# A change to a kernel

A Trainium2 kernel in raw Bass. Each change is traced through the code before it is run; then its result is given, and at the end why.

## The inputs

From the reference program:

~~~python
D_MODEL = 2048
BATCH = 1
SEQ = 256
DEPTH = 1
MEM_LEN = 256
HEAD_DIM = 128
D_MIX = D_MODEL
N_MOBA_HEADS = D_MIX // 2 // HEAD_DIM
MOBA_WIDTH = N_MOBA_HEADS * HEAD_DIM
N_MEM_HEADS = 4
MEM_WIDTH = N_MEM_HEADS * HEAD_DIM
POOL_WIDTH = D_MIX - MOBA_WIDTH - MEM_WIDTH
POOL_WINDOWS = (2, 4, 8, 16)
N_POOL_GROUPS = len(POOL_WINDOWS)
POOL_GROUP_DIM = POOL_WIDTH // N_POOL_GROUPS
MOBA_BLOCK = 256
MOBA_TOPK = 3
QUERY_CHUNK = 32
EPS = 1e-6
IN_SIZES = (MOBA_WIDTH, MOBA_WIDTH, MOBA_WIDTH, MOBA_WIDTH,
            POOL_WIDTH, POOL_WIDTH,
            MEM_WIDTH, MEM_WIDTH)
D_IN = sum(IN_SIZES)
IN_OFFSETS = [int(o) for o in np.cumsum(IN_SIZES)[:-1]]
kernel_name = "hybrid_moba_pool_memory_layer"
_drawn_inputs = setup_inputs
def setup_inputs(seed: int = 0) -> dict:
    key = jax.random.key(seed)
    ks = jax.random.split(key, 11)
    f32 = jnp.float32
    x = jax.random.normal(ks[0], (BATCH, SEQ, D_MODEL), f32)
    mem = jax.random.normal(ks[1], (BATCH, MEM_LEN, D_MODEL), f32)
    norm_g = 1.0 + 0.02 * jax.random.normal(ks[2], (DEPTH, D_MODEL), f32)
    mem_norm_g = 1.0 + 0.02 * jax.random.normal(ks[3], (DEPTH, D_MODEL), f32)
    w_in = jax.random.normal(ks[4], (DEPTH, D_MODEL, D_IN), f32) * D_MODEL ** -0.5
    w_mem_kv = jax.random.normal(ks[5], (DEPTH, D_MODEL, 2 * MEM_WIDTH), f32) * D_MODEL ** -0.5
    w_pool = jax.random.normal(ks[6], (DEPTH, N_POOL_GROUPS, POOL_GROUP_DIM, POOL_GROUP_DIM), f32) * POOL_GROUP_DIM ** -0.5
    pool_scale = 1.0 + 0.1 * jax.random.normal(ks[7], (DEPTH, POOL_WIDTH), f32)
    w_out = jax.random.normal(ks[8], (DEPTH, D_MIX, D_MODEL), f32) * D_MIX ** -0.5
    final_norm_g = 1.0 + 0.02 * jax.random.normal(ks[9], (D_MODEL,), f32)
    return {"x": x, "mem": mem, "norm_g": norm_g, "mem_norm_g": mem_norm_g,
            "w_in": w_in, "w_mem_kv": w_mem_kv, "w_pool": w_pool,
            "pool_scale": pool_scale, "w_out": w_out, "final_norm_g": final_norm_g}
def setup_inputs(seed=0):
    import zlib
    import numpy as np
    out = dict(_drawn_inputs(seed))
    spreads = {}
    factors = {'norm_g': 7.001, 'mem_norm_g': 8.0, 'final_norm_g': 2.789}
    for name, (base, spread) in spreads.items():
        noise = np.random.default_rng([zlib.crc32(name.encode()), seed]).standard_normal(out[name].shape)
        drawn = base * np.exp(spread * noise) if base else spread * noise
        out[name] = __import__('jax').numpy.asarray(drawn.astype(out[name].dtype))
    for name, factor in factors.items():
        out[name] = (out[name] * factor).astype(out[name].dtype)
    return out
~~~

## The kernel

This version passes the check below. Parts that the changes do not touch are left out, as marked.

~~~python
from contextlib import ExitStack
import concourse.bass as bass
from concourse import mybir
F32 = mybir.dt.float32
F32R = mybir.dt.float32r
ALU = mybir.AluOpType
ACT = mybir.ActivationFunctionType
AX = mybir.AxisListType
P = 128
D = 2048
S = 256
M = 256
HD = 128
KT = D // P
COLS = 512
NF = COLS // P
TH = S // P
EPS = 1e-6
SCALE = HD ** -0.5
WINDOWS = (2, 4, 8, 16)
PAD = WINDOWS[-1] // 2
MASKED = -3.0e38
TPP = 2
PPG = KT // TPP
RAW = 8
SPLIT = 4
(MK, MV, Q0, Q1, K0, K1, V0, V1, GA0, GA1, U, GP, QM, GM, OUT0) = range(15)
GROUPS = OUT0 + D // COLS
LAST = GROUPS - 1
PIECES = GROUPS * PPG
TOKENS_ON_ROWS = (MV, V0, V1)
CAUSAL_JOBS = {V1: 0, GA0: 1}
MEM_JOB = GM
JOBS = (V1, GA0, GM)
BRANCHES = (V1, GA0, GP, GM)
GATES = (GA0, GA1, GP, GM)
def build(nc, x, mem, norm_g, mem_norm_g, w_in, w_mem_kv, w_pool, pool_scale, w_out, final_g, out):
    with ExitStack() as ctx:
        def sb(name, shape, dt=F32, stack=ctx):
            return stack.enter_context(nc.sbuf_tensor(name, shape, dt))
        def sem(name):
            return ctx.enter_context(nc.semaphore(name))
# ... lines 43 to 45 left out
        early = ExitStack()
        xT = sb("xT", [P, KT, 2, S], F32R, early)
        early.close()
        w_end = sb("w_end", [P, PPG - SPLIT, 2, TPP, COLS], F32R)
        early = ExitStack()
        mem_nat = sb("mem_nat", [P, TH, D], F32, early)
        x_nat = sb("x_nat", [P, TH, D], F32, early)
# ... lines 53 to 55 left out
        memT = sb("memT", [P, KT, 2, S], F32R, early)
# ... lines 57 to 61 left out
        x_res = sb("x_res", [P, TH, D])
# ... lines 63 to 67 left out
        mkT = sb("mkT", [P, NF, S])
        mv = sb("mv", [P, TH, COLS])
# ... lines 70 to 77 left out
        early.close()
        early = ExitStack()
        squares = sb("squares", [P, D], F32, early)
        end_scaled = sb("end_scaled", [P, TH, COLS], F32, early)
        early.close()
        probs_end = sb("probs_end", [P, 2 * NF, 2 * S])
        att = sb("att", [P, 2, NF, S])
        part_b = sb("part_b", [P, NF, S])
        gate = sb("gate", [P, NF, S])
        ident = sb("ident", [P, P])
        mask = sb("mask", [P, P])
        rows = sb("rows", [2 * KT + NF, P])
        cols = sb("cols", [P, 2 * KT + NF])
        wp = sb("wp", [P, NF, P])
        inv_cnt = sb("inv_cnt", [P, NF, WINDOWS[-1]])
# ... lines 93 to 97 left out
        rstd_in = sb("rstd_in", [P, 2, TH])
        ssq = sb("ssq", [P, TH, D // COLS])
        sst = sb("sst", [P, TH])
        ms = sb("ms", [P, TH])
        rstd = sb("rstd", [P, TH])
        power = sb("power", [P, 2])
        ps = ctx.enter_context(nc.psum_tensor("ps", [P, 8, 512], F32))
        landed = [sem(f"landed{i}") for i in range(RAW)]
        rows_landed = sem("rows_landed")
        wp_landed = sem("wp_landed")
        mem_landed = [sem(f"mem_landed{i}") for i in range(TH)]
        x_landed = [sem(f"x_landed{i}") for i in range(TH)]
        fg_landed = sem("fg_landed")
        res_landed = sem("res_landed")
        hi_done = sem("hi_done")
        lo_done = sem("lo_done")
        piece_used = sem("piece_used")
        consts_ready = sem("consts_ready")
        pool_self = sem("pool_self")
        rows_turned = sem("rows_turned")
        cols_ready = sem("cols_ready")
        squared = sem("squared")
        ms_ready = sem("ms_ready")
        rstd_ready = sem("rstd_ready")
        scaled = sem("scaled")
        turned = sem("turned")
        turned_hi = sem("turned_hi")
        turned_lo = sem("turned_lo")
        part_b_ready = sem("part_b_ready")
        evacuated = sem("evacuated")
# ... lines 128 to 134 left out
        att_ready = sem("att_ready")
        pads_zero = sem("pads_zero")
        pooled_ready = sem("pooled_ready")
        mixed = sem("mixed")
        gate_exp = sem("gate_exp")
        y_ready = sem("y_ready")
        y_hi = sem("y_hi")
        y_lo = sem("y_lo")
        summed = sem("summed")
        sq_done = sem("sq_done")
        weighted = sem("weighted")
        half_used = sem("half_used")
        ms2_ready = sem("ms2_ready")
        rstd2_ready = sem("rstd2_ready")
        finished_dve = sem("finished_dve")
        finished_act = sem("finished_act")
        stored = sem("stored")
        dve_self = sem("dve_self")
        def pieces_of(w):
            return w.rearrange("(a t p) (g c) -> g a p t c", t=TPP, p=P, c=COLS)
        kv_dram, in_dram, out_w_dram = pieces_of(w_mem_kv[0]), pieces_of(w_in[0]), pieces_of(w_out[0])
        mem_dram = mem[0].rearrange("(h p) d -> h p d", p=P)
        x_dram = x[0].rearrange("(h p) d -> h p d", p=P)
        out_dram = out[0].rearrange("(h p) d -> h p d", p=P)
        def bank0(g):
            return 4 * (g % 2)
        def halves_of(n):
            if n >= LAST * PPG + SPLIT:
                e = n - LAST * PPG - SPLIT
                return w_end[:, e, 0], w_end[:, e, 1]
            return w_hi[:, n % SPLIT], w_lo[:, n % SPLIT]
        block = ctx.enter_context(nc.Block())
        @block.sync
        def _(sp):
            for h in range(TH):
                sp.dma_start(mem_nat[:, h], mem_dram[h]).then_inc(mem_landed[h], 16)
            for a in range(PPG):
                sp.dma_start(w_raw[:, a], kv_dram[0, a]).then_inc(landed[a], 16)
                if a == 3:
                    for h in range(TH):
                        sp.dma_start(x_nat[:, h], x_dram[h]).then_inc(x_landed[h], 16)
            for a in range(PPG):
                sp.wait_ge(lo_done, a + 1)
                sp.dma_start(w_raw[:, a], kv_dram[1, a]).then_inc(landed[a], 16)
# ... lines 179 to 186 left out
                    sp.dma_start(w_raw[:, a], out_w_dram[bass.ds(g, 1), a].rearrange("g p t c -> p (g t) c")
                                 ).then_inc(landed[a], 16)
            for h in range(TH):
                sp.wait_ge(finished_dve, h + 1)
                sp.dma_start(out_dram[h, :, 0:D // 2], x_res[:, h, 0:D // 2]).then_inc(stored, 16)
                sp.wait_ge(finished_act, 2 * (h + 1))
                sp.dma_start(out_dram[h, :, D // 2:D - COLS],
                             x_res[:, h, D // 2:D - COLS]).then_inc(stored, 16)
                sp.dma_start(out_dram[h, :, D - COLS:], end_scaled[:, h]).then_inc(stored, 16)
            sp.wait_ge(stored, 16 * 3 * TH)
        @block.gpsimd
        def _(pool):
            pool.memset(ident[:, :], 0.0).then_inc(pool_self, 1)
            pool.memset(mask[:, :], 0.0).then_inc(pool_self, 1)
            pool.memset(power[:, :], -0.5).then_inc(consts_ready, 1)
            pool.wait_ge(pool_self, 2)
            pool.affine_select(out=ident[:, :], in_=ident[:, :], compare_op=ALU.not_equal, fill=1.0, base=0,
                               pattern=[[-1, P]], channel_multiplier=1).then_inc(consts_ready, 1)
            pool.affine_select(out=mask[:, :], in_=mask[:, :], compare_op=ALU.is_ge, fill=MASKED, base=0,
# ... lines 206 to 211 left out
            for i in range(2):
                pool.wait_ge(ms_ready, i + 1)
                pool.tensor_tensor(rstd_in[:, i], ms_in[:, i], power[:, :], ALU.pow).then_inc(rstd_ready, 1)
            pool.wait_ge(pv_done, 4)
            for buf in (u_pad, sum_a, sum_b):
                pool.memset(buf[:, :, 0:PAD], 0.0).then_inc(pads_zero, 1)
            pool.wait_ge(fg_landed, 16)
            for g in range(OUT0, LAST):
                c = (g - OUT0) * COLS
                pool.wait_ge(sq_done, TH * (g - OUT0 + 1))
# ... lines 222 to 227 left out
        @block.tensor
        def _(pe):
            def turn_input(nat, i, kts, bank):
                for n, kt in enumerate(kts):
                    for h in range(TH):
                        c = (n % 2) * S + h * P
                        t = pe.transpose(ps[:, bank + n // 2, c:c + P], nat[:, h, kt * P:(kt + 1) * P], ident[:, :])
                    if n % 2:
                        t.then_inc(turned, 1)
            def rows_are_features(n, moving):
                hi, lo = halves_of(n)
# ... lines 239 to 260 left out
            def scores(g, pair):
                for f in range(2 * pair, 2 * pair + 2):
                    b = bank0(g + 1) + f
                    if g == MEM_JOB:
                        for h in range(TH):
                            m = pe.matmul(ps[:, b, h * M:(h + 1) * M], qmT[:, f, h * P:(h + 1) * P], mkT[:, f, :],
                                          start=True, stop=True)
                    else:
# ... lines 269 to 297 left out
                                      start=False, stop=True)
                m.then_inc(pv_done, 1)
            pe.wait_ge(rows_landed, 48)
            pe.wait_ge(consts_ready, 3)
            pe.transpose(ps[:, 4, 0:2 * KT + NF], rows[:, :], ident[0:2 * KT + NF, 0:2 * KT + NF]).then_inc(rows_turned, 1)
            pe.wait_ge(scaled, 2)
            turn_input(mem_nat, 0, range(0, 8), 0)
            pe.wait_ge(cols_ready, 1)
            turn_input(mem_nat, 0, range(8, 16), 4)
            for n in range(PIECES):
                g, a = divmod(n, PPG)
                if a == 0 and 2 <= g < OUT0 + 2:
# ... lines 310 to 314 left out
                if a == 0 and g == Q0:
                    pe.wait_ge(turned_lo, KT)
                if g == MK:
                    pe.wait_ge(turned_lo, a + 1 if a else 4)
                if g == MV and a == 0:
                    pe.wait_ge(turned_lo, KT // 2)
                if g >= OUT0 and a % 2 == 0:
                    pe.wait_ge(y_lo, min(a // 2 + 1, len(GATES)))
                pe.wait_ge(lo_done, n + 1)
# ... lines 324 to 330 left out
                    rows_are_tokens(n, memT if g == MV else xT).then_inc(piece_used, 1)
                else:
                    rows_are_features(n, memT if g == MK else xT)
                if g == MV and a in (1, 3):
                    if a == 1:
                        pe.wait_ge(evacuated, MK + 1)
                        pe.wait_ge(scaled, 4)
                    else:
                        pe.wait_ge(turned_lo, KT // 2 + 4)
                    turn_input(x_nat, 1, range(4 * (a - 1), 4 * (a - 1) + 8), 0)
# ... lines 341 to 355 left out
                    for i in range(NF):
                        m = pe.matmul(ps[:, bank0(g + 1) + i, 0:S], wp[:, i, :], u_pad[:, i, PAD:], start=True, stop=True)
                    m.then_inc(mixed, 1)
                if g == QM and a == 0:
                    pass
            for a in range(PPG):
                m = rows_are_tokens(LAST * PPG + a, yT, range(1, 2))
            m.then_inc(half_used, 1)
        @block.scalar
        def _(act):
            def split_hi(n):
                act.wait_ge(landed[n % RAW], 16 * (n // RAW + 1))
                if SPLIT <= n < LAST * PPG + SPLIT:
                    act.wait_ge(piece_used, n - SPLIT + 1)
                elif n == LAST * PPG + SPLIT:
                    act.wait_ge(piece_used, GM * PPG + PPG)
                act.activation(halves_of(n)[0], w_raw[:, n % RAW], ACT.Copy).then_inc(hi_done, 1)
            def square_input(nat, i, h, landed_sem):
                act.wait_ge(landed_sem, 16)
                if 2 * i + h:
                    act.wait_ge(squared, 2 * i + h)
                act.activation(squares[:, :], nat[:, h, :], ACT.Square,
                               accum_out=ssq_in[:, i, h:h + 1]).then_inc(squared, 1)
            def turned_to_hi(dst, i, b, bank):
                act.wait_ge(turned, KT // 2 * i + b + 1)
                for kt in (2 * b, 2 * b + 1):
                    gain = (KT if i == 0 else 0) + kt
                    m = act.activation(dst[:, kt, 0], ps[:, bank + b % 4, kt % 2 * S:(kt % 2 + 1) * S], ACT.Copy,
                                       scale=cols[:, gain:gain + 1])
                m.then_inc(turned_hi, 1)
# ... lines 386 to 395 left out
            def copy_probsT(g, pair):
                j = 2 * JOBS.index(g) + pair
                act.wait_ge(probs_turned, j + 1)
                w = 2 * S if g == MEM_JOB else S + P
                b = bank0(g + 1) + 2 * pair
                dst = probs_end[:, NF + 2 * pair:NF + 2 * pair + 2] if g == MEM_JOB else probsT[:, 2 * pair:2 * pair + 2]
                act.activation(dst[:, :, 0:w], ps[:, b:b + 2, 0:w], ACT.Copy).then_inc(probsT_ready, 1)
            def copy_att(g, pair):
                j = JOBS.index(g)
                act.wait_ge(pv_done, 2 * j + pair + 1)
                if g == MEM_JOB:
                    act.wait_ge(y_ready, 2)
                b = bank0(g + 1) + 2 * pair
                act.activation(att[:, min(j, 1), 2 * pair:2 * pair + 2], ps[:, b:b + 2, 0:S],
                               ACT.Copy).then_inc(att_ready, 1)
            act.dma_start(rows[0:KT, :], norm_g.rearrange("a (r c) -> (a r) c", c=P)).then_inc(rows_landed, 16)
            act.dma_start(rows[KT:2 * KT, :], mem_norm_g.rearrange("a (r c) -> (a r) c", c=P)).then_inc(rows_landed, 16)
            act.dma_start(rows[2 * KT:, :], pool_scale.rearrange("a (r c) -> (a r) c", c=P)).then_inc(rows_landed, 16)
            act.dma_start(wp[:, :, :], w_pool[0].rearrange("g c d -> c g d")).then_inc(wp_landed, 16)
            for h in range(TH):
                square_input(mem_nat, 0, h, mem_landed[h])
            split_hi(0)
            act.wait_ge(cols_ready, 1)
            for b in range(KT // 2):
                turned_to_hi(memT, 0, b, 4 * (b // 4))
                if b in (1, 3, 5):
                    split_hi(b // 2 + 1)
            for n in range(PIECES):
                g, a = divmod(n, PPG)
                if a == PPG - 1 and g < OUT0 and g not in TOKENS_ON_ROWS:
                    act.wait_ge(piece_used, n + 1)
                    if g >= 1:
                        act.wait_ge(evacuated, g)
                    if g - 1 in GATES:
                        act.wait_ge(y_ready, GATES.index(g - 1) + 1)
                    act.activation(part_b[:, :, :], ps[:, bank0(g):bank0(g) + NF, S:2 * S], ACT.Copy,
                                   scale=SCALE if g in (Q0, Q1, QM) else 1.0).then_inc(part_b_ready, 1)
                if n + SPLIT < PIECES:
                    split_hi(n + SPLIT)
                if g == MK and a in (2, 3):
                    square_input(x_nat, 1, a - 2, x_landed[a - 2])
                if g == MV and a in (1, 3):
                    for b in range(2 * (a - 1), 2 * (a - 1) + 4):
                        turned_to_hi(xT, 1, b, 0)
# ... lines 440 to 455 left out
                                  ).then_inc(fg_landed, 16)
                if g == GP and a == 4:
                    act.wait_ge(mixed, 1)
                    act.wait_ge(y_ready, 1)
                    for i in range(NF):
                        m = act.activation(att[:, 0, i], ps[:, bank0(g + 1) + i, 0:S], ACT.Copy,
                                           scale=cols[:, 2 * KT + i:2 * KT + i + 1])
                        if i % 2:
                            m.then_inc(att_ready, 1)
                if g - 1 in GATES:
                    i = GATES.index(g - 1)
                    if a == 1:
                        act.wait_ge(evacuated, g)
                        act.activation(part_b[:, :, :], gate[:, :, :], ACT.Exp, scale=-1.0).then_inc(gate_exp, 1)
                    if a == 3:
                        act.wait_ge(y_ready, i + 1)
                        act.activation(yT[:, NF * i:NF * (i + 1), 0], gate[:, :, :], ACT.Copy).then_inc(y_hi, 1)
                if OUT0 <= g < LAST and a == PPG - 1:
                    c = (g - OUT0) * COLS
# ... lines 475 to 479 left out
            for h in range(TH):
                act.wait_ge(summed, LAST - OUT0 + h + 1)
                act.wait_ge(sq_done, TH * (LAST - OUT0) + h)
                act.activation(squares[:, 0:COLS], x_res[:, h, D - COLS:], ACT.Square,
                               accum_out=ssq[:, h, LAST - OUT0:]).then_inc(sq_done, 1)
                act.wait_ge(rstd2_ready, h + 1)
                act.wait_ge(weighted, TH * (LAST - OUT0))
                act.activation(end_scaled[:, h], end_scaled[:, h], ACT.Copy, scale=rstd[:, h:h + 1]).then_inc(finished_act, 1)
                act.activation(x_res[:, h, D // 2:D - COLS], x_res[:, h, D // 2:D - COLS], ACT.Copy,
                               scale=rstd[:, h:h + 1]).then_inc(finished_act, 1)
        @block.vector
        def _(dve):
            steps = [0]
            def settle(ins):
                steps[0] += 1
                ins.then_inc(dve_self, 1)
                dve.wait_ge(dve_self, steps[0])
            def split_lo(n):
                hi, lo = halves_of(n)
                dve.wait_ge(hi_done, n + 1)
                dve.tensor_tensor(lo, w_raw[:, n % RAW], hi.bitcast(F32), ALU.subtract).then_inc(lo_done, 1)
            def rms_input(nat, i):
                dve.wait_ge(squared, 2 * i + 2)
                dve.tensor_scalar(ms_in[:, i], ssq_in[:, i], 1.0 / D, EPS, ALU.mult, ALU.add).then_inc(ms_ready, 1)
                dve.wait_ge(rstd_ready, i + 1)
                for h in range(TH):
                    dve.tensor_scalar(nat[:, h, :], nat[:, h, :], rstd_in[:, i, h:h + 1], None,
                                      ALU.mult).then_inc(scaled, 1)
            def turned_to_lo(dst, i, b, bank):
                dve.wait_ge(turned_hi, KT // 2 * i + b + 1)
                for kt in (2 * b, 2 * b + 1):
                    gain = (KT if i == 0 else 0) + kt
                    m = dve.scalar_tensor_tensor(out=dst[:, kt, 1], in0=ps[:, bank + b % 4, kt % 2 * S:(kt % 2 + 1) * S],
                                                 scalar=cols[:, gain:gain + 1], in1=dst[:, kt, 0].bitcast(F32),
                                                 op0=ALU.mult, op1=ALU.subtract)
                m.then_inc(turned_lo, 1)
            def evacuate(g):
                if g in TOKENS_ON_ROWS:
                    dst = {MV: mv[:, :, :], V0: v[:, :, 0:COLS], V1: v[:, :, COLS:]}[g]
                    dve.tensor_copy(dst, ps[:, bank0(g):bank0(g) + TH, :]).then_inc(evacuated, 1)
                    return
                dst = {MK: mkT, QM: qmT, Q0: qT[:, 0:NF], Q1: qT[:, NF:], K0: kT[:, 0:NF], K1: kT[:, NF:],
# ... lines 522 to 554 left out
            def pool_windows():
                dve.wait_ge(evacuated, U + 1)
                dve.wait_ge(pads_zero, 3)
                dve.wait_ge(consts_ready, 3 + NF)
                src = u_pad
                for i in range(NF):
                    dst, sh = (sum_a, sum_b)[i % 2], 1 << i
# ... lines 562 to 571 left out
                                             in1=u_pad[:, i, rest], op0=ALU.mult, op1=ALU.subtract
                                             ).then_inc(pooled_ready, 1)
            dve.wait_ge(rows_turned, 1)
            dve.tensor_copy(cols[:, :], ps[:, 4, 0:2 * KT + NF]).then_inc(cols_ready, 1)
            rms_input(mem_nat, 0)
            split_lo(0)
            for b in range(KT // 2):
                turned_to_lo(memT, 0, b, 4 * (b // 4))
                if b in (1, 3, 5):
                    split_lo(b // 2 + 1)
            for n in range(PIECES):
                g, a = divmod(n, PPG)
                if a == PPG - 1 and g < OUT0:
                    dve.wait_ge(piece_used, n + 1)
                    evacuate(g)
                if n + SPLIT < PIECES:
                    split_lo(n + SPLIT)
                if g == MK and a == 3:
                    rms_input(x_nat, 1)
                if g == MV and a in (1, 3):
                    for b in range(2 * (a - 1), 2 * (a - 1) + 4):
                        turned_to_lo(xT, 1, b, 0)
# ... lines 594 to 602 left out
                    pool_windows()
                if g - 1 in GATES:
                    i = GATES.index(g - 1)
                    if a == 2:
                        dve.wait_ge(gate_exp, i + 1)
                        settle(dve.tensor_scalar(part_b[:, :, :], part_b[:, :, :], 1.0, None, ALU.add))
                        settle(dve.reciprocal(part_b[:, :, :], part_b[:, :, :]))
                        settle(dve.tensor_tensor(gate[:, :, :], gate[:, :, :], part_b[:, :, :], ALU.mult))
                        dve.wait_ge(att_ready, 2 * (i + 1))
                        dve.tensor_tensor(gate[:, :, :], gate[:, :, :], att[:, i % 2], ALU.mult).then_inc(y_ready, 1)
                    if a == 3:
                        dve.wait_ge(y_hi, i + 1)
                        own = slice(NF * i, NF * (i + 1))
# ... lines 616 to 621 left out
                    c = (g - OUT0) * COLS
                    dve.tensor_tensor(x_res[:, :, c:c + COLS], ps[:, bank0(g):bank0(g) + TH, :],
                                      x_res[:, :, c:c + COLS], ALU.add).then_inc(summed, 1)
            for h in range(TH):
                dve.wait_ge(half_used, h + 1)
                dve.tensor_tensor(x_res[:, h, D - COLS:], ps[:, bank0(LAST) + h, :], x_res[:, h, D - COLS:],
                                  ALU.add).then_inc(summed, 1)
                dve.wait_ge(summed, LAST - OUT0 + h + 1)
                dve.wait_ge(fg_landed, 16)
                dve.tensor_tensor(end_scaled[:, h], x_res[:, h, D - COLS:], fg[:, D - COLS:], ALU.mult)
                dve.wait_ge(sq_done, TH * (LAST - OUT0) + h + 1)
                settle(dve.tensor_reduce(sst[:, h:h + 1], ssq[:, h, :], AX.X, ALU.add))
                dve.tensor_scalar(ms[:, h:h + 1], sst[:, h:h + 1], 1.0 / D, EPS, ALU.mult, ALU.add).then_inc(ms2_ready, 1)
                dve.wait_ge(rstd2_ready, h + 1)
                dve.wait_ge(weighted, TH * (LAST - OUT0))
                dve.tensor_scalar(x_res[:, h, 0:D // 2], x_res[:, h, 0:D // 2], rstd[:, h:h + 1], None,
                                  ALU.mult).then_inc(finished_dve, 1)
_INS = ["x", "mem", "norm_g", "mem_norm_g", "w_in", "w_mem_kv", "w_pool", "pool_scale", "w_out", "final_norm_g"]
def kernel(**inputs):
    import numpy as _np
# ... lines 642 to 646 left out
    for name in _INS:
        a = _np.ascontiguousarray(inputs[name])
        arrays[f"in_{name}"] = a
        args.append(nc.dram_tensor(f"in_{name}", a.shape, _mybir.dt.from_np(a.dtype), kind="ExternalInput").ap())
    args.append(nc.dram_tensor("out_0", (1, S, D), F32, kind="ExternalOutput").ap())
# ... lines 652 to 655 left out
~~~

## The check

Each version is built for the chip and then run in the instruction-level simulator with its race detector on. The run must end, and the outputs must be finite and agree with the reference within bounds. A version can fail by a data race, a semaphore race, a deadlock, NaN or inf, wrong values, a read of memory that it has not written, or a refusal by the build. The simulator fills memory that was never written with NaN and refuses most reads of bytes that still belong to an earlier tile.

## Change 1, to the kernel above

~~~diff
--- before.py
+++ after.py
@@ -20,6 +20,7 @@
 WINDOWS = (2, 4, 8, 16)
 PAD = WINDOWS[-1] // 2
 MASKED = -3.0e38
+MEM_BLOCKS = 4
 TPP = 2
 PPG = KT // TPP
 RAW = 8
@@ -46,7 +47,7 @@
         early = ExitStack()
         xT = sb("xT", [P, KT, 2, S], F32R, early)
         early.close()
-        w_end = sb("w_end", [P, PPG - SPLIT, 2, TPP, COLS], F32R)
+        w_end = sb("w_end", [P, SPLIT, 2, TPP, COLS], F32R)
         early = ExitStack()
         mem_nat = sb("mem_nat", [P, TH, D], F32, early)
         x_nat = sb("x_nat", [P, TH, D], F32, early)
@@ -78,6 +79,10 @@
         early.close()
         early = ExitStack()
         squares = sb("squares", [P, D], F32, early)
+        kept = ExitStack()
+        diag = sb("diag", [P, TH, P], F32, kept)
+        mem_rstd = sb("mem_rstd", [P, 1, M], F32, kept)
+        kept.close()
         end_scaled = sb("end_scaled", [P, TH, COLS], F32, early)
         early.close()
         probs_end = sb("probs_end", [P, 2 * NF, 2 * S])
@@ -86,6 +91,7 @@
         gate = sb("gate", [P, NF, S])
         ident = sb("ident", [P, P])
         mask = sb("mask", [P, P])
+        ones = sb("ones", [P, P])
         rows = sb("rows", [2 * KT + NF, P])
         cols = sb("cols", [P, 2 * KT + NF])
         wp = sb("wp", [P, NF, P])
@@ -105,7 +111,7 @@
         landed = [sem(f"landed{i}") for i in range(RAW)]
         rows_landed = sem("rows_landed")
         wp_landed = sem("wp_landed")
-        mem_landed = [sem(f"mem_landed{i}") for i in range(TH)]
+        mem_landed = [sem(f"mem_landed{i}") for i in range(MEM_BLOCKS)]
         x_landed = [sem(f"x_landed{i}") for i in range(TH)]
         fg_landed = sem("fg_landed")
         res_landed = sem("res_landed")
@@ -120,6 +126,10 @@
         ms_ready = sem("ms_ready")
         rstd_ready = sem("rstd_ready")
         scaled = sem("scaled")
+        diag_ready = sem("diag_ready")
+        spread = sem("spread")
+        spread_read = sem("spread_read")
+        mk_scaled = sem("mk_scaled")
         turned = sem("turned")
         turned_hi = sem("turned_hi")
         turned_lo = sem("turned_lo")
@@ -137,6 +147,8 @@
         pooled_ready = sem("pooled_ready")
         mixed = sem("mixed")
         gate_exp = sem("gate_exp")
+        gate_exp_1 = sem("gate_exp_1")
+        gate_recip = sem("gate_recip")
         y_ready = sem("y_ready")
         y_hi = sem("y_hi")
         y_lo = sem("y_lo")
@@ -153,26 +165,32 @@
         def pieces_of(w):
             return w.rearrange("(a t p) (g c) -> g a p t c", t=TPP, p=P, c=COLS)
         kv_dram, in_dram, out_w_dram = pieces_of(w_mem_kv[0]), pieces_of(w_in[0]), pieces_of(w_out[0])
-        mem_dram = mem[0].rearrange("(h p) d -> h p d", p=P)
         x_dram = x[0].rearrange("(h p) d -> h p d", p=P)
         out_dram = out[0].rearrange("(h p) d -> h p d", p=P)
         def bank0(g):
             return 4 * (g % 2)
         def halves_of(n):
-            if n >= LAST * PPG + SPLIT:
-                e = n - LAST * PPG - SPLIT
-                return w_end[:, e, 0], w_end[:, e, 1]
+            if LAST * PPG <= n < LAST * PPG + SPLIT:
+                return w_end[:, n % SPLIT, 0], w_end[:, n % SPLIT, 1]
             return w_hi[:, n % SPLIT], w_lo[:, n % SPLIT]
+        def pieces_to_split(n):
+            ahead = n - (LAST * PPG - SPLIT)
+            if ahead < 0:
+                return range(n + SPLIT, n + SPLIT + 1)
+            return range(min(n + SPLIT + ahead, PIECES), min(n + SPLIT + ahead + 2, PIECES))
         block = ctx.enter_context(nc.Block())
         @block.sync
         def _(sp):
-            for h in range(TH):
-                sp.dma_start(mem_nat[:, h], mem_dram[h]).then_inc(mem_landed[h], 16)
+            sp.dma_start(rows[0:KT, :], norm_g.rearrange("a (r c) -> (a r) c", c=P)).then_inc(rows_landed, 16)
+            sp.dma_start(rows[KT:2 * KT, :], mem_norm_g.rearrange("a (r c) -> (a r) c", c=P)).then_inc(rows_landed, 16)
+            sp.dma_start(rows[2 * KT:, :], pool_scale.rearrange("a (r c) -> (a r) c", c=P)).then_inc(rows_landed, 16)
             for a in range(PPG):
+                if a < MEM_BLOCKS:
+                    c = slice(a * (D // MEM_BLOCKS), (a + 1) * (D // MEM_BLOCKS))
+                    sp.dma_start(mem_nat[:, :, c], mem[0, :, c].rearrange("(h p) d -> p h d", p=P)).then_inc(mem_landed[a], 16)
                 sp.dma_start(w_raw[:, a], kv_dram[0, a]).then_inc(landed[a], 16)
-                if a == 3:
-                    for h in range(TH):
-                        sp.dma_start(x_nat[:, h], x_dram[h]).then_inc(x_landed[h], 16)
+                if a in (5, 6):
+                    sp.dma_start(x_nat[:, a - 5], x_dram[a - 5]).then_inc(x_landed[a - 5], 16)
             for a in range(PPG):
                 sp.wait_ge(lo_done, a + 1)
                 sp.dma_start(w_raw[:, a], kv_dram[1, a]).then_inc(landed[a], 16)
@@ -187,18 +205,19 @@
                     sp.dma_start(w_raw[:, a], out_w_dram[bass.ds(g, 1), a].rearrange("g p t c -> p (g t) c")
                                  ).then_inc(landed[a], 16)
             for h in range(TH):
-                sp.wait_ge(finished_dve, h + 1)
-                sp.dma_start(out_dram[h, :, 0:D // 2], x_res[:, h, 0:D // 2]).then_inc(stored, 16)
-                sp.wait_ge(finished_act, 2 * (h + 1))
-                sp.dma_start(out_dram[h, :, D // 2:D - COLS],
-                             x_res[:, h, D // 2:D - COLS]).then_inc(stored, 16)
+                for i in range(3):
+                    c = slice(i * COLS, (i + 1) * COLS)
+                    sp.wait_ge(finished_dve, 3 * h + i + 1)
+                    sp.dma_start(out_dram[h, :, c], x_res[:, h, c]).then_inc(stored, 16)
+                sp.wait_ge(finished_act, h + 1)
                 sp.dma_start(out_dram[h, :, D - COLS:], end_scaled[:, h]).then_inc(stored, 16)
-            sp.wait_ge(stored, 16 * 3 * TH)
+            sp.wait_ge(stored, 16 * 4 * TH)
         @block.gpsimd
         def _(pool):
             pool.memset(ident[:, :], 0.0).then_inc(pool_self, 1)
             pool.memset(mask[:, :], 0.0).then_inc(pool_self, 1)
             pool.memset(power[:, :], -0.5).then_inc(consts_ready, 1)
+            pool.memset(ones[:, :], 1.0).then_inc(consts_ready, 1)
             pool.wait_ge(pool_self, 2)
             pool.affine_select(out=ident[:, :], in_=ident[:, :], compare_op=ALU.not_equal, fill=1.0, base=0,
                                pattern=[[-1, P]], channel_multiplier=1).then_inc(consts_ready, 1)
@@ -212,9 +231,23 @@
             for i in range(2):
                 pool.wait_ge(ms_ready, i + 1)
                 pool.tensor_tensor(rstd_in[:, i], ms_in[:, i], power[:, :], ALU.pow).then_inc(rstd_ready, 1)
+            pool.wait_ge(evacuated, MK + 1)
+            pool.wait_ge(spread_read, 1)
+            pool.tensor_tensor(mkT[:, :, :], mkT[:, :, :], mem_rstd[:, :, :].to_broadcast([P, NF, M]),
+                               ALU.mult).then_inc(mk_scaled, 1)
+            def gated(i):
+                pool.wait_ge(gate_exp, i + 1)
+                pool.wait_ge(att_ready, 2 * (i + 1))
+                pool.tensor_tensor(gate[:, :, :], gate[:, :, :], att[:, i % 2], ALU.mult).then_inc(pool_self, 1)
+                pool.wait_ge(pool_self, 2 + WINDOWS[-1] + i + 1)
+                for f in range(NF):
+                    pool.wait_ge(gate_recip, NF * i + f + 1)
+                    pool.tensor_tensor(gate[:, f], gate[:, f], part_b[:, f], ALU.mult).then_inc(y_ready, 1)
             pool.wait_ge(pv_done, 4)
             for buf in (u_pad, sum_a, sum_b):
                 pool.memset(buf[:, :, 0:PAD], 0.0).then_inc(pads_zero, 1)
+            for i in range(len(GATES)):
+                gated(i)
             pool.wait_ge(fg_landed, 16)
             for g in range(OUT0, LAST):
                 c = (g - OUT0) * COLS
@@ -228,11 +261,11 @@
         @block.tensor
         def _(pe):
             def turn_input(nat, i, kts, bank):
-                for n, kt in enumerate(kts):
+                for kt in kts:
                     for h in range(TH):
-                        c = (n % 2) * S + h * P
-                        t = pe.transpose(ps[:, bank + n // 2, c:c + P], nat[:, h, kt * P:(kt + 1) * P], ident[:, :])
-                    if n % 2:
+                        c = kt % 2 * S + h * P
+                        t = pe.transpose(ps[:, bank + kt // 2 % 4, c:c + P], nat[:, h, kt * P:(kt + 1) * P], ident[:, :])
+                    if kt % 2:
                         t.then_inc(turned, 1)
             def rows_are_features(n, moving):
                 hi, lo = halves_of(n)
@@ -262,6 +295,7 @@
                 for f in range(2 * pair, 2 * pair + 2):
                     b = bank0(g + 1) + f
                     if g == MEM_JOB:
+                        pe.wait_ge(mk_scaled, 1)
                         for h in range(TH):
                             m = pe.matmul(ps[:, b, h * M:(h + 1) * M], qmT[:, f, h * P:(h + 1) * P], mkT[:, f, :],
                                           start=True, stop=True)
@@ -298,12 +332,11 @@
                                       start=False, stop=True)
                 m.then_inc(pv_done, 1)
             pe.wait_ge(rows_landed, 48)
-            pe.wait_ge(consts_ready, 3)
-            pe.transpose(ps[:, 4, 0:2 * KT + NF], rows[:, :], ident[0:2 * KT + NF, 0:2 * KT + NF]).then_inc(rows_turned, 1)
-            pe.wait_ge(scaled, 2)
-            turn_input(mem_nat, 0, range(0, 8), 0)
-            pe.wait_ge(cols_ready, 1)
-            turn_input(mem_nat, 0, range(8, 16), 4)
+            pe.wait_ge(consts_ready, 4)
+            pe.transpose(ps[:, 0, 0:2 * KT + NF], rows[:, :], ident[0:2 * KT + NF, 0:2 * KT + NF]).then_inc(rows_turned, 1)
+            for b in range(MEM_BLOCKS // 2):
+                pe.wait_ge(mem_landed[b], 16)
+                turn_input(mem_nat, 0, range(4 * b, 4 * b + 4), 4)
             for n in range(PIECES):
                 g, a = divmod(n, PPG)
                 if a == 0 and 2 <= g < OUT0 + 2:
@@ -315,9 +348,11 @@
                 if a == 0 and g == Q0:
                     pe.wait_ge(turned_lo, KT)
                 if g == MK:
-                    pe.wait_ge(turned_lo, a + 1 if a else 4)
+                    pe.wait_ge(turned_lo, a + 1)
+                if g == MK and a == 0:
+                    pe.wait_ge(cols_ready, 1)
                 if g == MV and a == 0:
-                    pe.wait_ge(turned_lo, KT // 2)
+                    pe.wait_ge(spread_read, 1)
                 if g >= OUT0 and a % 2 == 0:
                     pe.wait_ge(y_lo, min(a // 2 + 1, len(GATES)))
                 pe.wait_ge(lo_done, n + 1)
@@ -331,10 +366,20 @@
                     rows_are_tokens(n, memT if g == MV else xT).then_inc(piece_used, 1)
                 else:
                     rows_are_features(n, memT if g == MK else xT)
+                if g == MK and a in (1, 2):
+                    pe.wait_ge(mem_landed[a + 1], 16)
+                    pe.wait_ge(turned_lo, 2 * a)
+                    turn_input(mem_nat, 0, range(4 * a + 4, 4 * a + 8), 4)
+                if g == MK and a == 5:
+                    pe.wait_ge(turned_lo, KT // 2)
+                    pe.wait_ge(diag_ready, 1)
+                    for h in range(TH):
+                        m = pe.matmul(ps[:, 4, h * P:(h + 1) * P], ones[:, :], diag[:, h], start=True, stop=True)
+                    m.then_inc(spread, 1)
                 if g == MV and a in (1, 3):
                     if a == 1:
                         pe.wait_ge(evacuated, MK + 1)
-                        pe.wait_ge(scaled, 4)
+                        pe.wait_ge(scaled, 2)
                     else:
                         pe.wait_ge(turned_lo, KT // 2 + 4)
                     turn_input(x_nat, 1, range(4 * (a - 1), 4 * (a - 1) + 8), 0)
@@ -356,8 +401,6 @@
                     for i in range(NF):
                         m = pe.matmul(ps[:, bank0(g + 1) + i, 0:S], wp[:, i, :], u_pad[:, i, PAD:], start=True, stop=True)
                     m.then_inc(mixed, 1)
-                if g == QM and a == 0:
-                    pass
             for a in range(PPG):
                 m = rows_are_tokens(LAST * PPG + a, yT, range(1, 2))
             m.then_inc(half_used, 1)
@@ -365,13 +408,14 @@
         def _(act):
             def split_hi(n):
                 act.wait_ge(landed[n % RAW], 16 * (n // RAW + 1))
-                if SPLIT <= n < LAST * PPG + SPLIT:
+                if SPLIT <= n < LAST * PPG:
                     act.wait_ge(piece_used, n - SPLIT + 1)
-                elif n == LAST * PPG + SPLIT:
-                    act.wait_ge(piece_used, GM * PPG + PPG)
+                elif n == LAST * PPG:
+                    act.wait_ge(piece_used, OUT0 * PPG)
+                elif n >= LAST * PPG + SPLIT:
+                    act.wait_ge(piece_used, n - 2 * SPLIT + 1)
                 act.activation(halves_of(n)[0], w_raw[:, n % RAW], ACT.Copy).then_inc(hi_done, 1)
-            def square_input(nat, i, h, landed_sem):
-                act.wait_ge(landed_sem, 16)
+            def square_input(nat, i, h):
                 if 2 * i + h:
                     act.wait_ge(squared, 2 * i + h)
                 act.activation(squares[:, :], nat[:, h, :], ACT.Square,
@@ -404,22 +448,14 @@
                 j = JOBS.index(g)
                 act.wait_ge(pv_done, 2 * j + pair + 1)
                 if g == MEM_JOB:
-                    act.wait_ge(y_ready, 2)
+                    act.wait_ge(y_ready, 2 * NF)
                 b = bank0(g + 1) + 2 * pair
                 act.activation(att[:, min(j, 1), 2 * pair:2 * pair + 2], ps[:, b:b + 2, 0:S],
                                ACT.Copy).then_inc(att_ready, 1)
-            act.dma_start(rows[0:KT, :], norm_g.rearrange("a (r c) -> (a r) c", c=P)).then_inc(rows_landed, 16)
-            act.dma_start(rows[KT:2 * KT, :], mem_norm_g.rearrange("a (r c) -> (a r) c", c=P)).then_inc(rows_landed, 16)
-            act.dma_start(rows[2 * KT:, :], pool_scale.rearrange("a (r c) -> (a r) c", c=P)).then_inc(rows_landed, 16)
-            act.dma_start(wp[:, :, :], w_pool[0].rearrange("g c d -> c g d")).then_inc(wp_landed, 16)
-            for h in range(TH):
-                square_input(mem_nat, 0, h, mem_landed[h])
-            split_hi(0)
             act.wait_ge(cols_ready, 1)
-            for b in range(KT // 2):
-                turned_to_hi(memT, 0, b, 4 * (b // 4))
-                if b in (1, 3, 5):
-                    split_hi(b // 2 + 1)
+            for b in range(KT // 4):
+                turned_to_hi(memT, 0, b, 4)
+                split_hi(b)
             for n in range(PIECES):
                 g, a = divmod(n, PPG)
                 if a == PPG - 1 and g < OUT0 and g not in TOKENS_ON_ROWS:
@@ -427,13 +463,22 @@
                     if g >= 1:
                         act.wait_ge(evacuated, g)
                     if g - 1 in GATES:
-                        act.wait_ge(y_ready, GATES.index(g - 1) + 1)
+                        act.wait_ge(y_ready, NF * (GATES.index(g - 1) + 1))
                     act.activation(part_b[:, :, :], ps[:, bank0(g):bank0(g) + NF, S:2 * S], ACT.Copy,
                                    scale=SCALE if g in (Q0, Q1, QM) else 1.0).then_inc(part_b_ready, 1)
-                if n + SPLIT < PIECES:
-                    split_hi(n + SPLIT)
-                if g == MK and a in (2, 3):
-                    square_input(x_nat, 1, a - 2, x_landed[a - 2])
+                if g == MK and a in (1, 2):
+                    turned_to_hi(memT, 0, 2 * a + 2, 4)
+                    turned_to_hi(memT, 0, 2 * a + 3, 4)
+                for m in pieces_to_split(n):
+                    split_hi(m)
+                if g == MK and a == 3:
+                    for b in range(MEM_BLOCKS):
+                        act.wait_ge(mem_landed[b], 16)
+                if g == MK and a in (3, 4):
+                    square_input(mem_nat, 0, a - 3)
+                if g == MK and a in (5, 6):
+                    act.wait_ge(x_landed[a - 5], 16)
+                    square_input(x_nat, 1, a - 5)
                 if g == MV and a in (1, 3):
                     for b in range(2 * (a - 1), 2 * (a - 1) + 4):
                         turned_to_hi(xT, 1, b, 0)
@@ -456,19 +501,21 @@
                                   ).then_inc(fg_landed, 16)
                 if g == GP and a == 4:
                     act.wait_ge(mixed, 1)
-                    act.wait_ge(y_ready, 1)
+                    act.wait_ge(y_ready, NF)
                     for i in range(NF):
                         m = act.activation(att[:, 0, i], ps[:, bank0(g + 1) + i, 0:S], ACT.Copy,
                                            scale=cols[:, 2 * KT + i:2 * KT + i + 1])
                         if i % 2:
                             m.then_inc(att_ready, 1)
+                if g in GATES and a == PPG - 1:
+                    act.wait_ge(evacuated, g + 1)
+                    act.activation(part_b[:, :, :], gate[:, :, :], ACT.Exp, scale=-1.0).then_inc(gate_exp, 1)
+                    act.wait_ge(gate_exp, GATES.index(g) + 1)
+                    act.activation(part_b[:, :, :], part_b[:, :, :], ACT.Copy, bias=1.0).then_inc(gate_exp_1, 1)
                 if g - 1 in GATES:
                     i = GATES.index(g - 1)
-                    if a == 1:
-                        act.wait_ge(evacuated, g)
-                        act.activation(part_b[:, :, :], gate[:, :, :], ACT.Exp, scale=-1.0).then_inc(gate_exp, 1)
                     if a == 3:
-                        act.wait_ge(y_ready, i + 1)
+                        act.wait_ge(y_ready, NF * (i + 1))
                         act.activation(yT[:, NF * i:NF * (i + 1), 0], gate[:, :, :], ACT.Copy).then_inc(y_hi, 1)
                 if OUT0 <= g < LAST and a == PPG - 1:
                     c = (g - OUT0) * COLS
@@ -483,10 +530,7 @@
                 act.activation(squares[:, 0:COLS], x_res[:, h, D - COLS:], ACT.Square,
                                accum_out=ssq[:, h, LAST - OUT0:]).then_inc(sq_done, 1)
                 act.wait_ge(rstd2_ready, h + 1)
-                act.wait_ge(weighted, TH * (LAST - OUT0))
                 act.activation(end_scaled[:, h], end_scaled[:, h], ACT.Copy, scale=rstd[:, h:h + 1]).then_inc(finished_act, 1)
-                act.activation(x_res[:, h, D // 2:D - COLS], x_res[:, h, D // 2:D - COLS], ACT.Copy,
-                               scale=rstd[:, h:h + 1]).then_inc(finished_act, 1)
         @block.vector
         def _(dve):
             steps = [0]
@@ -498,13 +542,9 @@
                 hi, lo = halves_of(n)
                 dve.wait_ge(hi_done, n + 1)
                 dve.tensor_tensor(lo, w_raw[:, n % RAW], hi.bitcast(F32), ALU.subtract).then_inc(lo_done, 1)
-            def rms_input(nat, i):
+            def mean_square(i):
                 dve.wait_ge(squared, 2 * i + 2)
                 dve.tensor_scalar(ms_in[:, i], ssq_in[:, i], 1.0 / D, EPS, ALU.mult, ALU.add).then_inc(ms_ready, 1)
-                dve.wait_ge(rstd_ready, i + 1)
-                for h in range(TH):
-                    dve.tensor_scalar(nat[:, h, :], nat[:, h, :], rstd_in[:, i, h:h + 1], None,
-                                      ALU.mult).then_inc(scaled, 1)
             def turned_to_lo(dst, i, b, bank):
                 dve.wait_ge(turned_hi, KT // 2 * i + b + 1)
                 for kt in (2 * b, 2 * b + 1):
@@ -514,8 +554,13 @@
                                                  op0=ALU.mult, op1=ALU.subtract)
                 m.then_inc(turned_lo, 1)
             def evacuate(g):
+                if g == MV:
+                    for h in range(TH):
+                        m = dve.tensor_scalar(mv[:, h], ps[:, bank0(g) + h, :], rstd_in[:, 0, h:h + 1], None, ALU.mult)
+                    m.then_inc(evacuated, 1)
+                    return
                 if g in TOKENS_ON_ROWS:
-                    dst = {MV: mv[:, :, :], V0: v[:, :, 0:COLS], V1: v[:, :, COLS:]}[g]
+                    dst = {V0: v[:, :, 0:COLS], V1: v[:, :, COLS:]}[g]
                     dve.tensor_copy(dst, ps[:, bank0(g):bank0(g) + TH, :]).then_inc(evacuated, 1)
                     return
                 dst = {MK: mkT, QM: qmT, Q0: qT[:, 0:NF], Q1: qT[:, NF:], K0: kT[:, 0:NF], K1: kT[:, NF:],
@@ -555,7 +600,7 @@
             def pool_windows():
                 dve.wait_ge(evacuated, U + 1)
                 dve.wait_ge(pads_zero, 3)
-                dve.wait_ge(consts_ready, 3 + NF)
+                dve.wait_ge(consts_ready, 4 + NF)
                 src = u_pad
                 for i in range(NF):
                     dst, sh = (sum_a, sum_b)[i % 2], 1 << i
@@ -573,21 +618,35 @@
                                              ).then_inc(pooled_ready, 1)
             dve.wait_ge(rows_turned, 1)
             dve.tensor_copy(cols[:, :], ps[:, 4, 0:2 * KT + NF]).then_inc(cols_ready, 1)
-            rms_input(mem_nat, 0)
-            split_lo(0)
-            for b in range(KT // 2):
-                turned_to_lo(memT, 0, b, 4 * (b // 4))
-                if b in (1, 3, 5):
-                    split_lo(b // 2 + 1)
+            for b in range(KT // 4):
+                turned_to_lo(memT, 0, b, 4)
+                split_lo(b)
             for n in range(PIECES):
                 g, a = divmod(n, PPG)
                 if a == PPG - 1 and g < OUT0:
                     dve.wait_ge(piece_used, n + 1)
                     evacuate(g)
-                if n + SPLIT < PIECES:
-                    split_lo(n + SPLIT)
-                if g == MK and a == 3:
-                    rms_input(x_nat, 1)
+                if g == MK and a in (1, 2):
+                    turned_to_lo(memT, 0, 2 * a + 2, 4)
+                    turned_to_lo(memT, 0, 2 * a + 3, 4)
+                for m in pieces_to_split(n):
+                    split_lo(m)
+                if g == MK and a == 4:
+                    mean_square(0)
+                if g == MK and a == 5:
+                    dve.wait_ge(rstd_ready, 1)
+                    for h in range(TH):
+                        m = dve.tensor_scalar(diag[:, h], ident[:, :], rstd_in[:, 0, h:h + 1], None, ALU.mult)
+                    m.then_inc(diag_ready, 1)
+                if g == MK and a == 6:
+                    dve.wait_ge(spread, 1)
+                    dve.tensor_copy(mem_rstd[:, 0, :], ps[:, 4, 0:M]).then_inc(spread_read, 1)
+                    mean_square(1)
+                if g == MV and a == 0:
+                    dve.wait_ge(rstd_ready, 2)
+                    for h in range(TH):
+                        dve.tensor_scalar(x_nat[:, h, :], x_nat[:, h, :], rstd_in[:, 1, h:h + 1], None,
+                                          ALU.mult).then_inc(scaled, 1)
                 if g == MV and a in (1, 3):
                     for b in range(2 * (a - 1), 2 * (a - 1) + 4):
                         turned_to_lo(xT, 1, b, 0)
@@ -603,13 +662,9 @@
                     pool_windows()
                 if g - 1 in GATES:
                     i = GATES.index(g - 1)
-                    if a == 2:
-                        dve.wait_ge(gate_exp, i + 1)
-                        settle(dve.tensor_scalar(part_b[:, :, :], part_b[:, :, :], 1.0, None, ALU.add))
-                        settle(dve.reciprocal(part_b[:, :, :], part_b[:, :, :]))
-                        settle(dve.tensor_tensor(gate[:, :, :], gate[:, :, :], part_b[:, :, :], ALU.mult))
-                        dve.wait_ge(att_ready, 2 * (i + 1))
-                        dve.tensor_tensor(gate[:, :, :], gate[:, :, :], att[:, i % 2], ALU.mult).then_inc(y_ready, 1)
+                    for f in {0: (0, 1), 1: (2,), 2: (3,)}.get(a, ()):
+                        dve.wait_ge(gate_exp_1, i + 1)
+                        dve.reciprocal(part_b[:, f], part_b[:, f]).then_inc(gate_recip, 1)
                     if a == 3:
                         dve.wait_ge(y_hi, i + 1)
                         own = slice(NF * i, NF * (i + 1))
@@ -622,6 +677,9 @@
                     c = (g - OUT0) * COLS
                     dve.tensor_tensor(x_res[:, :, c:c + COLS], ps[:, bank0(g):bank0(g) + TH, :],
                                       x_res[:, :, c:c + COLS], ALU.add).then_inc(summed, 1)
+            dve.wait_ge(sq_done, TH * (LAST - OUT0))
+            settle(dve.tensor_reduce(sst[:, :], ssq[:, :, 0:LAST - OUT0], AX.X, ALU.add))
+            settle(dve.tensor_scalar(sst[:, :], sst[:, :], 1.0 / D, EPS, ALU.mult, ALU.add))
             for h in range(TH):
                 dve.wait_ge(half_used, h + 1)
                 dve.tensor_tensor(x_res[:, h, D - COLS:], ps[:, bank0(LAST) + h, :], x_res[:, h, D - COLS:],
@@ -630,12 +688,13 @@
                 dve.wait_ge(fg_landed, 16)
                 dve.tensor_tensor(end_scaled[:, h], x_res[:, h, D - COLS:], fg[:, D - COLS:], ALU.mult)
                 dve.wait_ge(sq_done, TH * (LAST - OUT0) + h + 1)
-                settle(dve.tensor_reduce(sst[:, h:h + 1], ssq[:, h, :], AX.X, ALU.add))
-                dve.tensor_scalar(ms[:, h:h + 1], sst[:, h:h + 1], 1.0 / D, EPS, ALU.mult, ALU.add).then_inc(ms2_ready, 1)
+                dve.tensor_scalar(ms[:, h:h + 1], ssq[:, h, LAST - OUT0:], 1.0 / D, sst[:, h:h + 1], ALU.mult,
+                                  ALU.add).then_inc(ms2_ready, 1)
                 dve.wait_ge(rstd2_ready, h + 1)
                 dve.wait_ge(weighted, TH * (LAST - OUT0))
-                dve.tensor_scalar(x_res[:, h, 0:D // 2], x_res[:, h, 0:D // 2], rstd[:, h:h + 1], None,
-                                  ALU.mult).then_inc(finished_dve, 1)
+                for c in range(0, D - COLS, COLS):
+                    dve.tensor_scalar(x_res[:, h, c:c + COLS], x_res[:, h, c:c + COLS], rstd[:, h:h + 1], None,
+                                      ALU.mult).then_inc(finished_dve, 1)
 _INS = ["x", "mem", "norm_g", "mem_norm_g", "w_in", "w_mem_kv", "w_pool", "pool_scale", "w_out", "final_norm_g"]
 def kernel(**inputs):
     import numpy as _np
~~~

### Trace

1. Hunks in the diff's order.
- `MEM_BLOCKS = 4`. `w_end` is allocated with `SPLIT` entries (PPG - SPLIT = 8 - 4 = 4, the same size).
- `diag` and `mem_rstd` lie in a closed stack under `end_scaled`. `ones` is new, 512 bytes per partition.
- `mem_landed` grows to 4. New semaphores: diag_ready, spread, spread_read, mk_scaled, gate_exp_1, gate_recip.
- `halves_of` and `pieces_to_split` use `w_end` for the first four pieces of LAST.
- SP loads `rows`, then the `mem` column blocks between weight pieces. `x_nat` comes at a = 5 and 6. Stores become four per h.
- Pool gains the `ones` memset, the `mkT` scaling and `gated(i)`.
- PE: `turn_input` indexes by kt. The rows transpose goes to bank 0, mem transposes use banks 4 to 7, and a ones-by-diag matmul writes bank 4.
- ACT: new split waits, later squares, exp moved to a = 7 with a +1 copy.
- DVE: `mean_square`, a scaled `mv`, diag, spread copy, per-f reciprocals, a two-part final sum.

2. `w_end`. LAST = 18, PPG = 8, so LAST * PPG = 144 and PIECES = 152. `halves_of(144..147)` gives `w_end` 0 to 3, and 148..151 gives `w_hi` 0 to 3. At n = 139, ahead = -1 and piece 143 is split. At n = 140, range(144, 146); n = 141, range(146, 148); n = 142, range(148, 150); n = 143, range(150, 152); n = 144, range(152, 152), empty. Each piece is split once. Piece 148 reuses the halves of 140 and waits for `piece_used` n - 2*SPLIT + 1 = 141, which is piece 140 used. That wait is met by a piece PE reaches without needing 148. Closed.

3. Aliases. `w_end` lies where `xT` lies, and the first piece of LAST waits `piece_used` OUT0 * PPG = 112, the end of GM, the last user of `xT`. `diag` and `mem_rstd` follow `squares` and share bytes with `end_scaled`. `end_scaled` is written by `dve.tensor_tensor(end_scaled[:, h], ...)` at the very end. The `mem_rstd` reader increments `mk_scaled`, which PE waits for in the GM job before it increments the later counts that DVE depends on. Closed.

4. The start: who makes `cols`? PE waits `rows_landed` 48 and `consts_ready` 4 (power, ones, ident and, presumably in the partly hidden statement, mask). It then runs
`pe.transpose(ps[:, 0, 0:2 * KT + NF], rows[:, :], ...).then_inc(rows_turned, 1)`.
The transposed gains are in bank 0, columns 0 to 35. The DVE reader is an unchanged line:
`dve.wait_ge(rows_turned, 1)`
`dve.tensor_copy(cols[:, :], ps[:, 4, 0:2 * KT + NF]).then_inc(cols_ready, 1)`.
It reads bank 4, columns 0 to 35. Is bank 4 written before that point? The PE statements before `rows_turned` write bank 0 alone, and no ACT or DVE instruction writes PSUM earlier. So the copy does not read the gains.

5. What writes bank 4 next? PE continues with
`for b in range(MEM_BLOCKS // 2): pe.wait_ge(mem_landed[b], 16); turn_input(mem_nat, 0, range(4 * b, 4 * b + 4), 4)`.
For kt = 0, h = 0 the target is `ps[:, 4 + 0, 0:128]`, which covers columns 0 to 35 of bank 4. The only wait between the rows transpose and this write is `mem_landed[0]`, raised by an SP DMA that waits for nothing on DVE. PE's wait for `cols_ready` was removed from this prologue; it now stands under `if g == MK and a == 0`, after all of these transposes. So nothing orders DVE's read of bank 4 with PE's write of the same columns. The reverse order is missing too, since `rows_turned` was incremented before the write.

6. Does a later chain save it? ACT's `act.wait_ge(cols_ready, 1)` holds `turned_to_hi`, not PE's transposes. With b = 0 and b = 1, kt 0..7 go to banks 4, 5, 6 and 7 with no wait on an evacuation. The pair is therefore unordered on every schedule: same bank, same quadrants, overlapping bytes, TensorE writing and VectorE reading. The Trainium skill's PSUM page says such simultaneous access raises a collision and that readers mostly get wrong data. The suspicion stands as a data race.

7. Second effect of the same line. The three `rows` DMAs are issued before the first mem block, a transfer of 128 x 2 x 512 x 4 = 512 KiB, so the copy may well run before the first mem transpose. Bank 4 then holds the NaN fill, and `cols` carries NaN into `scale=cols[:, gain:gain + 1]` and all of memT. If the transpose runs first, `cols` holds raw values of mem and the results are wrong but finite. Either value follows from the timing; the missing order does not.

8. Bank 4 afterwards. At MK a = 1, PE waits `turned_lo` 2 before kt 8..11 go to banks 4 and 5. b = 0, 1 were read there by ACT (`turned_hi`) and then DVE. At a = 2 it waits `turned_lo` 4 for banks 6 and 7. At a = 5 it waits `turned_lo` 8 and `diag_ready` 1 before the ones matmul. MV at a = 0 waits `spread_read`. These close. The MK matmuls use bank0(0) = 0, and `cols_ready` before them would have guarded a bank 0 reader; it guards no such reader here.

9. `mkT` scaling. Pool reads `mkT` after `evacuated` 1 and `mem_rstd` after `spread_read` 1, all in SBUF, so no Pool operand is in PSUM. The MEM_JOB scores wait `mk_scaled`. MV is scaled per token by `rstd_in[:, 0]`; `spread` implies rstd_ready 1. Closed.

10. Gates. The exp at a = 7 waits `evacuated` g + 1. The +1 copy waits on the exp's own `gate_exp`. Each reciprocal waits `gate_exp_1`, and Pool multiplies after `gate_recip` NF*i + f + 1. The next part_b write waits `y_ready` NF*(i+1). `pool_self` is waited at 2 + 16 + i + 1; the sixteen hidden increments are in left-out lines and are not judged. The `evacuate` and job bodies are partly left out.

11. End. `ms` takes `sst` as a pointer scalar after two settled steps. `finished_dve` reaches 6 and the stores wait 3h + i + 1. `stored` reaches 16 * 8. These agree.

12. Weighing. The bank mismatch is met first, in the opening microseconds, before any weight is used. The unordered read and write of bank 4 exists whatever the timing. The NaN fill and a read of never-written PSUM come from the same line and depend on which side runs first. The forecast is a failure reported as a data race on PSUM bank 4, with NaN or an unwritten read as the nearest alternatives.

Verdict before the run: it fails with a data race (chance of passing: 3 in 100).

### Result

The version read memory that it had not written, or went out of bounds.

~~~text
RuntimeError: Attempt to read data for psum tensor ps (id: 1) accessed memory that's uninitialized
~~~

## Trying a fix

Steps 4 and 7 found it: `ps` is uninitialized where the `cols` copy reads bank 4, because the changed transpose fills bank 0. Reading bank 0 puts it under PE's `cols_ready` wait. Separately, the change dropped the only printed `wp` load; a repair must restore it too.

~~~diff
--- before.py
+++ after.py
@@ -453,4 +453,5 @@
                 act.activation(att[:, min(j, 1), 2 * pair:2 * pair + 2], ps[:, b:b + 2, 0:S],
                                ACT.Copy).then_inc(att_ready, 1)
+            act.dma_start(wp[:, :, :], w_pool[0].rearrange("g c d -> c g d")).then_inc(wp_landed, 16)
             act.wait_ge(cols_ready, 1)
             for b in range(KT // 4):
@@ -618,5 +619,5 @@
                                              ).then_inc(pooled_ready, 1)
             dve.wait_ge(rows_turned, 1)
-            dve.tensor_copy(cols[:, :], ps[:, 4, 0:2 * KT + NF]).then_inc(cols_ready, 1)
+            dve.tensor_copy(cols[:, :], ps[:, 0, 0:2 * KT + NF]).then_inc(cols_ready, 1)
             for b in range(KT // 4):
                 turned_to_lo(memT, 0, b, 4)
~~~

The copy now reads the 36 columns that the transpose wrote, and PE's wait for `cols_ready` precedes the first MK matmul into bank 0. The restored DMA writes `wp` once and supplies `wp_landed`, as before the change. The main risks are a left-out second load of `wp`, the hidden `pool_self` increments, and a cycle between Pool's `pv_done` wait and ACT's `y_ready` waits. No printed line shows any of these, so a pass is likely. Chance of passing: 85 in 100.

The patched version failed with a data race.

~~~text
RaceCondition: Single-core race (core 0)
WRITE(probsT) without proper synchronization with prior op READ(mem_rstd) which is Pool instruction #34, but this WRITE is only synchronized with Pool instructions through #33.
Prior Instruction I-288 :  PL TensorTensor wait:S[spread_read]>=1 out=[dt.float32@mkT_set:[[1024, 128], [1, 1024]]] in=[dt.float32@mkT_set:[[1024, 128], [1, 1024]], dt.float32@mem_rstd_set:[[256, 128], [0, 4], [1, 256]]] op=AluOpType.mult  update:S[mk_scaled]++1
Current Instruction I-3102 : ACT Activation wait:S[probs_turned]>=1 out=[dt.float32@probsT_set:[[2048, 128], [512, 2], [1, 384]]] in=[dt.float32@ps_set:[[4096, 128], [512, 2], [1, 384]], 0, 1, 0] func=ActivationFunctionType.Copy  update:S[probsT_ready]++1
~~~

### A second try, on top of the first

The uninitialized read is gone; another fault that it hid shows. ACT's `copy_probsT` writes `probsT` over bytes of `mem_rstd`, whose left-out declaration evidently overlaps. The reader is Pool #34, the `mkT` multiply that the change added. ACT's write waits for `probs_turned` 1, so this is job V1, the first in `JOBS`. Its order reaches Pool #33 only. The change made PE wait for `mk_scaled` only in `MEM_JOB`, the third job, so the printed waits protect `probs_end` but leave V1 and GA0 open. This repair puts Pool #34 before the first job's writes. Waiting in `scores` for every job does so at the head of the chain from scores through `probs_turned` to `probsT`, so other buffers written in that chain are covered too. It still orders the scaled `mkT` before its matmuls.

~~~diff
--- before.py
+++ after.py
@@ -295,6 +295,6 @@
                 for f in range(2 * pair, 2 * pair + 2):
                     b = bank0(g + 1) + f
+                    pe.wait_ge(mk_scaled, 1)
                     if g == MEM_JOB:
-                        pe.wait_ge(mk_scaled, 1)
                         for h in range(TH):
                             m = pe.matmul(ps[:, b, h * M:(h + 1) * M], qmT[:, f, h * P:(h + 1) * P], mkT[:, f, :],
~~~

PE passes `mk_scaled` 1 before V1's first score matmul, and `probsT` is made from those scores, so ACT's write follows Pool's read. No cycle arises: Pool's multiply needs only `evacuated` 1 and `spread_read` 1, both supplied before Q0, and `mk_scaled` is never consumed. The remaining risk is another hidden alias of `diag` or `mem_rstd` written outside the job chain, or a later fault in the new gate order that this race hid. Chance of passing: 84 in 100.

The patched version passed the check.

The run confirms that nothing races or deadlocks once `mk_scaled` precedes every job's scores; the patched version was not run on a chip. The patch cures the race and keeps Pool's scaling of `mkT`. The declaration of `probsT` and the lines that lead from the scores to `probs_turned` are left out, so the shared bytes and that chain rest on the second message and on the pass. The second try said that Pool's multiply needs only `evacuated` 1 and `spread_read` 1. In Pool's program order it also comes after the wait for `ms_ready` 2, which DVE supplies at MK a = 6, so that wait closes no cycle either. The patch gives up the freedom to start V1's score matmuls before that scaling ends; a wait in `copy_probsT` before the write would keep it and order the reported write. The restored `wp` load was tested only together with the bank edit, so its need is not proven.

## Why change 1 failed

The deciding rule, that a version can fail by a read of memory that it has not written, comes from the task's check. Before the change the rows transpose and its reader both named bank 4, and PE waited for `cols_ready` before any `mem` transpose went there.

The second fault has its own rule: buffers that share bytes need an order from the last read of one to the first write of the other. Before the change there was no `mem_rstd` for Pool to read, so the write to `probsT` needed no order after such a read. The added Pool read brought only the `MEM_JOB` wait, which comes after the first job's write.

A chip would be harmed by the bank mismatch (not run). Its `cols` would take stale PSUM contents or raw `mem` values instead of the gains. If the transpose overlapped the read, the PSUM page's collision rule would apply as well.

The trace in hindsight. Steps 4 and 5 found the lines of the first fault; step 12 chose the wrong report. It ranked the missing order first as existing "whatever the timing". Step 7 had already shown that the copy "may well run before the first mem transpose", and step 4 that nothing had written bank 4. That order meets the unwritten read at the copy itself. Step 7 also expected NaN to travel on, where the check refuses the read. The patched version does not have the bank 4 race.

Step 3 is where the second fault was missed. It names only `end_scaled` as sharing bytes with `diag` and `mem_rstd`. `probs_end`, allocated after `early.close()`, covers them too, and the second run shows that `probsT` shares bytes with `mem_rstd`. Step 3 rests on the GM job's wait and says "Closed", though V1 and GA0 come before that wait.

Step 2 miscounts. OUT0 = 14 and GROUPS = 18, so LAST = 17, LAST * PPG = 136 and PIECES = 144. The doubled splits run at n = 132 to 135, and piece 140 waits for `piece_used` 133. The closure survives.

Step 1 omits, and no step visits, the deleted `act.dma_start(wp[:, :, :], ...)`. No printed line of the failing version loads `wp` or raises `wp_landed`; no run tested that loss alone.

To carry over. When a change moves a PSUM result to another bank, check that the reader behind its semaphore names the new bank. If it still names the old one, find whether anything has written that bank before the earliest moment of the read, and rank that unwritten read before the race with a later writer. When a change adds a buffer over shared bytes, look for every later writer of those bytes, and check that each is ordered after the last read. A wait that stands before a later one of these writers does not cover the earlier ones.
